# A change to a kernel

A Trainium2 kernel in raw Bass. Each change is traced through the code before it is run; then its result is given, and at the end why.

## The inputs

From the reference program:

~~~python
D_MODEL = 1024
BATCH = 1
SEQ = 512
DEPTH = 2
EPS = 1e-6
ROPE_THETA = 10000.0
NEG = -1e30
TINY = 1e-30
Q_BLOCK = 128
NSA_HEADS = 8
NSA_KV_GROUPS = 2
NSA_HEAD_DIM = 64
CMP_BLOCK = 32
CMP_STRIDE = 16
CMP_HIDDEN = 4 * NSA_HEAD_DIM
SLC_BLOCK = 64
SLC_TOPK = 16
N_LOCAL_FORCED = 2
FORCE_BONUS = 1e4
SLC_Q_BLOCK = 64
WINDOW = 512
MLA_HEADS = 8
MLA_Q_LORA = 256
MLA_KV_LORA = 128
MLA_NOPE = 64
MLA_ROPE = 32
MLA_V = 64
D_FF = 4 * D_MODEL
NSA_Q_COLS = NSA_HEADS * NSA_HEAD_DIM
NSA_KV_COLS = 2 * NSA_KV_GROUPS * NSA_HEAD_DIM
NSA_GATE_COLS = 3 * NSA_HEADS
IN_SPLITS = (NSA_Q_COLS, NSA_KV_COLS, NSA_KV_COLS, NSA_KV_COLS, NSA_GATE_COLS,
             MLA_Q_LORA, MLA_KV_LORA, MLA_ROPE, D_MODEL, D_MODEL)
IN_COLS = sum(IN_SPLITS)
kernel_name = 'hybrid_nsa_mla_gated_block'
_gather_bg = jax.vmap(jax.vmap(lambda t, i: t[i]))
_drawn_inputs = setup_inputs
def setup_inputs(seed: int = 0) -> dict:
    key = jax.random.key(seed)
    ks = jax.random.split(key, 20)
    L = DEPTH
    hd = NSA_HEAD_DIM
    def nrm(k, shape, scale):
        return jax.random.normal(k, shape, jnp.float32) * scale
    def gain(k, shape):
        return 1.0 + nrm(k, shape, 0.02)
    return {
        'x': nrm(ks[0], (BATCH, SEQ, D_MODEL), 1.0),
        'attn_norm': gain(ks[1], (L, D_MODEL)),
        'w_in': nrm(ks[2], (L, D_MODEL, IN_COLS), D_MODEL ** -0.5),
        'cmp_pe': nrm(ks[3], (L, 2, CMP_BLOCK, hd), 0.1),
        'cmp_w1': nrm(ks[4], (L, 2, CMP_BLOCK * hd, CMP_HIDDEN), (CMP_BLOCK * hd) ** -0.5),
        'cmp_w2': nrm(ks[5], (L, 2, CMP_HIDDEN, hd), CMP_HIDDEN ** -0.5),
        'nsa_w_o': nrm(ks[6], (L, NSA_Q_COLS, D_MODEL), NSA_Q_COLS ** -0.5),
        'mla_q_norm': gain(ks[7], (L, MLA_Q_LORA)),
        'mla_kv_norm': gain(ks[8], (L, MLA_KV_LORA)),
        'mla_w_uq': nrm(ks[9], (L, MLA_Q_LORA, MLA_HEADS * (MLA_NOPE + MLA_ROPE)), MLA_Q_LORA ** -0.5),
        'mla_w_ukv': nrm(ks[10], (L, MLA_KV_LORA, MLA_HEADS * (MLA_NOPE + MLA_V)), MLA_KV_LORA ** -0.5),
        'mla_w_o': nrm(ks[11], (L, MLA_HEADS * MLA_V, D_MODEL), (MLA_HEADS * MLA_V) ** -0.5),
        'w_out': nrm(ks[12], (L, D_MODEL, D_MODEL), D_MODEL ** -0.5),
        'mlp_norm': gain(ks[13], (L, D_MODEL)),
        'w_up': nrm(ks[14], (L, D_MODEL, D_FF), D_MODEL ** -0.5),
        'w_down': nrm(ks[15], (L, D_FF, D_MODEL), D_FF ** -0.5),
        'final_norm': gain(ks[16], (D_MODEL,)),
    }
def setup_inputs(seed=0):
    import zlib
    import numpy as np
    out = dict(_drawn_inputs(seed))
    spreads = {}
    factors = {'attn_norm': 8.0,
     'cmp_pe': 2.711,
     'mla_q_norm': 8.0,
     'mla_kv_norm': 8.0,
     'final_norm': 2.846}
    for name, (base, spread) in spreads.items():
        noise = np.random.default_rng([zlib.crc32(name.encode()), seed]).standard_normal(out[name].shape)
        drawn = base * np.exp(spread * noise) if base else spread * noise
        out[name] = jnp.asarray(drawn.astype(out[name].dtype))
    for name, factor in factors.items():
        out[name] = (out[name] * factor).astype(out[name].dtype)
    return out
~~~

## The kernel

This version passes the check below. Parts that the changes do not touch are left out, as marked.

~~~python
from contextlib import ExitStack
import concourse.bass as bass
from concourse import mybir
F32 = mybir.dt.float32
R32 = mybir.dt.float32r
BF16 = mybir.dt.bfloat16
ACT = mybir.ActivationFunctionType
ALU = mybir.AluOpType
AX = mybir.AxisListType
P = 128
L = 2
S = 512
D = 1024
KT = D // P
QT = S // P
HD = 64
HEADS = 8
PAIRS = HEADS // 2
N_CMP = (S - 32) // 16 + 1
NC = 32
# ... lines 21 to 32 left out
UNIT = {item: u for u, item in enumerate(UNITS)}
# ... lines 34 to 42 left out
SN = {u: n for n, u in enumerate(SMALL)}
BN = {u: b for b, u in enumerate(BIG)}
NS, NB = len(SMALL), len(BIG)
# ... lines 46 to 53 left out
NSA_JOBS = [(t, e, br, qt) for t in range(PAIRS) for e in range(2) for br in range(2) for qt in reversed(range(QT))]
MLA_JOBS = [(t, e, 0, qt) for t in range(PAIRS) for e in range(2) for qt in reversed(range(QT))]
JOBS = NSA_JOBS + MLA_JOBS
NJ, NSA_NJ = len(JOBS), len(NSA_JOBS)
# ... lines 58 to 65 left out
PROB_ROWS = [0, 1, 2, 3, 6]
PIECES = 4
FIRST_STEPS = [0, 0, 1, 1, 2, 3, 4, 5, 6, 7, 8, 9]
# ... lines 69 to 71 left out
for n in range(len(DURING) * PIECES):
    at = FIRST_STEPS[n] if n < 3 * PIECES else 11 + (n - 3 * PIECES) * 4 // 3
    FILL[at].append((DURING[n // PIECES], n % PIECES))
for item, steps in ((("MLA", 1), (65, 66, 67, 71)), (("MLA", 2), (73, 74, 75, 78)), (("WA", 0), (76, 77, 79, 80)),
                    (("MLA", 3), (81, 82, 83, 86)), (("WA", 1), (84, 85, 87, 88)), (("WA", 2), (90, 91, 93, 94)),
                    (("WA", 3), (96, 97, 98, 99))):
# ... lines 78 to 139 left out
class Chain:
    def __init__(self, eng, sem):
        self.eng, self.sem, self.n = eng, sem, 0
    def restart(self):
        self.eng.sem_clear(self.sem)
        self.n = 0
    def mark(self, ins):
        ins.then_inc(self.sem, 1)
        self.n += 1
    def wait(self):
        self.eng.wait_ge(self.sem, self.n)
def build(nc, units, units_n, params, x_in, tables, cf32, cmasks, gates_dram, out):
    ctx = ExitStack()
    with ctx:
        def sb(name, shape, dt):
            return ctx.enter_context(nc.sbuf_tensor(name, shape, dt))
        def bank(name):
            return ctx.enter_context(nc.psum_tensor(name, [P, 512], F32))
        def sem(name):
            return ctx.enter_context(nc.semaphore(name))
# ... lines 160 to 168 left out
        with nc.sbuf_tensor("narrow", [P, 2, 2, 1024], R32) as narrow:
# ... lines 170 to 174 left out
        F = sb("F", [P, 8, S], F32)
# ... lines 176 to 190 left out
        nmx = sb("nmx", [P, 4], F32)
        sums = sb("sums", [P, 4], F32)
        rsum = sb("rsum", [P, 8], F32)
        QS = area[:, 0:4096].rearrange("p (h n) -> p h n", h=HEADS)
        KN = area[:, 4096:8192].rearrange("p (g b c n) -> p b g c n", b=2, g=2, c=2)
        VN = area[:, 8192:10240].rearrange("p (t b g n) -> p t b g n", t=QT, b=2, g=2)
# ... lines 197 to 204 left out
        kcmp = area_b[:, S + PT_STEP:S + PT_STEP + 4 * NC].rearrange("p (c n) -> p c n", c=2)
        HV = area_b[:, 4352:5376].rearrange("p (c j g n) -> p c j g n", c=2, j=2, g=2)
        ident, mask01 = constf[:, 0, :], constf[:, 1, :].rearrange("p (q n) -> p q n", q=QT)
        identb, causal = constb[:, 0, :], constb[:, 1, :]
# ... lines 209 to 211 left out
        G = [bank("G0"), bank("G1")]
        SB = [bank("S0"), bank("S1")]
        TP = [bank("T0"), bank("T1")]
        O = [bank("O0"), bank("O1")]
        PS = G + TP + O
# ... lines 217 to 222 stand in the diff
        def wslot(u):
            return narrow[:, SN[u] % 2] if u in SN else wsplit[:, BN[u] % 2]
        def staged(u):
            return stage_n[:, SN[u] % 2, :] if u in SN else stage[:, BN[u] % 2, :]
        def split_begins(eng, l, u, f=0):
# ... lines 228 to 246 left out
        def b_tile(m):
            return (SB + TP)[m % 4]
        def pt_view(slot, c, qt):
            if qt < 3:
                t = PT[:, slot, c, 0:QT * PT_STEP].rearrange("p (k n) -> p k n", n=PT_STEP)
                return t[:, 0:qt + 1, qt * P:(qt + 1) * P]
            t = PT[:, slot, c, P:P + QT * PT_STEP].rearrange("p (k n) -> p k n", n=PT_STEP)
            return t[:, 0:QT, 2 * P:3 * P]
        def tp_view(i, qt):
            return TP[i][:, 0:(qt + 1) * P].rearrange("p (k n) -> p k n", n=P)
        def closes(j):
            t, e, br, qt = JOBS[j]
            if qt > 0 or (j < NSA_NJ and br == 0):
# ... lines 260 to 269 stand in the diff
        late_gate = [E[:, 2, :], E[:, 3, :], F[:, 1, :], F[:, 2, :], F[:, 3, :], F[:, 0, :]]
        def late_gate_here(eng, l, m):
            eng.wait_ge(s_gld[m % 6], l * (32 if m % 6 < 2 else 16) + 16 * (m // 6 + 1))
        def prob(j, w):
            return F[:, PROB_ROWS[j % len(PROB_ROWS)], 0:w]
        s_const, s_init = sems("s_const", "s_init")
        s_params = sem("s_params")
        s_x = sems("s_x0", "s_x1", "s_x2", "s_x3")
        s_w = sems("s_w0", "s_w1")
        s_wn = sems("s_wn0", "s_wn1")
        s_whi, s_whin = sems("s_whi", "s_whin")
        s_wlon = sems("s_wlon0", "s_wlon1")
        s_wlo = sems("s_wlo0", "s_wlo1")
        s_wused = sem("s_wused")
        s_first = sem("s_first")
# ... lines 285 to 291 stand in the diff
        s_cosd, s_rot, s_roped = sems("s_cosd", "s_rot", "s_roped")
        s_rhi, s_rlo, s_kl = sems("s_rhi", "s_rlo", "s_kl")
        s_vhi, s_vlo = sems("s_vhi", "s_vlo")
        s_cc, s_tb, s_tbhi, s_tblo = sems("s_cc", "s_tb", "s_tbhi", "s_tblo")
        s_tgT, s_tg, s_gt = sems("s_tgT", "s_tg", "s_gt")
        s_pe1, s_swap, s_kpe = sems("s_pe1", "s_swap", "s_kpe")
        s_csq, s_cms, s_crms, s_cdiag, s_cspread = sems("s_csq", "s_cms", "s_crms", "s_cdiag", "s_cspread")
        s_cf, s_chi, s_clo = sems("s_cf", "s_chi", "s_clo")
        s_ty = sem("s_ty")
        s_gst = sems("s_gst0", "s_gst1")
        s_ald = sems("s_ald0", "s_ald1")
        s_gld = sems("s_gld0", "s_gld1", "s_gld2", "s_gld3", "s_gld4", "s_gld5")
        s_hcp, s_hsum, s_ht, s_hs = sems("s_hcp", "s_hsum", "s_ht", "s_hs")
        s_hT, s_hThi = sems("s_hT", "s_hThi")
        s_kchi = sem("s_kchi")
        s_cs, s_cmax, s_cexp, s_cw = sems("s_cs", "s_cmax", "s_cexp", "s_cw")
        s_cT, s_cThi = sems("s_cT", "s_cThi")
        s_scores, s_max, s_exp, s_rsum, s_scl = sems("s_scores", "s_max", "s_exp", "s_rsum", "s_scl")
        s_trans, s_phi, s_plo = sems("s_trans", "s_phi", "s_plo")
        s_pv = sem("s_pv")
        s_ohi, s_ofree, s_olo = sems("s_ohi", "s_ofree", "s_olo")
        s_mready, s_mhi, s_mlo = sems("s_mready", "s_mhi", "s_mlo")
        s_mab, s_mg, s_mghi, s_mglo = sems("s_mab", "s_mg", "s_mghi", "s_mglo")
        s_hsq, s_hhi, s_hlo = sems("s_hsq", "s_hhi", "s_hlo")
        s_fin, s_out = sems("s_fin", "s_out")
        s_stand = sem("s_stand")
        s_carry = sem("s_carry")
        s_dvec = sem("s_dvec")
# ... lines 320 to 358 left out
        def _(pool):
# ... lines 360 to 367 left out
            with pool.Fori(0, L) as l:
                def key_rest(br):
                    pool.wait_ge(s_rhi, l * 6 + (br + 1))
# ... lines 371 to 376 left out
                def scale(j):
                    pool.wait_ge(s_rsum, l * (NJ // 2) + (j // 2 + 1))
                    pool.sem_inc(s_stand, 1)
                    t, e, br, qt = JOBS[j]
                    p, col = prob(j, (qt + 1) * P), (1 + br) * HEADS + 2 * t + e
                    pool.tensor_scalar(p, p, rsum[:, j % 8:j % 8 + 1], gt[:, qt, col:col + 1] if j < NSA_NJ else 1.0,
                                       ALU.mult, ALU.mult).then_inc(s_scl, 1)
# ... lines 384 to 387 left out
                def store_gate(i):
                    pool.wait_ge(s_ty, l * NGATE + (i + 1))
                    pool.sem_inc(s_stand, 1)
                    pool.dma_start(gates_dram[i], Y[:, i % 2, :]).then_inc(s_gst[i % 2], 16)
                def output_rest(n, scaled):
                    half_ = slice(64 * (n % 2), 64 * (n % 2) + 64)
                    pool.wait_ge(s_scl, l * NJ + scaled)
# ... lines 395 to 398 left out
                def mla_key_rest(p, scaled):
                    pool.wait_ge(s_scl, l * NJ + scaled)
# ... lines 401 to 410 left out
                def load_gate(m):
# ... lines 412 to 416 left out
                    pool.sem_inc(s_stand, 1)
                    pool.dma_start(E[:, 2 + m % 2, :], gates_dram[m]).then_inc(s_ald[m % 2], 16)
                def load_late_gate(m):
# ... lines 420 to 422 left out
                    elif m < 6:
                        pool.wait_ge(s_plo, l * NJ + LATE_ROW[m])
                    else:
                        pool.wait_ge(s_mab, l * KT + (m - 5))
                    pool.sem_inc(s_stand, 1)
# ... lines 428 to 472 left out
        def _(act):
            def split_hi(l, u, f=0):
                split_begins(act, l, u, f)
                act.activation(wslot(u)[:, 0, :], staged(u), ACT.Copy).then_inc(s_whin if u in SN else s_whi, 1)
            def square(n, m, x_ready, gain):
# ... lines 478 to 481 left out
                act.activation(xg[:, 0, m, :], x[:, m, :], ACT.Copy, scale=gain).then_inc(s_xhi, 1)
            def root(n):
                act.wait_ge(s_ms, n + 1)
                act.activation(rc[:, 1, :], SB[1][:, 0:QT], ACT.Sqrt, scale=1.0 / D, bias=eps).then_inc(s_rms, 1)
            def spread(n):
                act.wait_ge(s_spread, n + 1)
                act.activation(rs[:, :], SB[0][:, :], ACT.Copy).then_inc(s_rs, 1)
            for i in range(4):
                act.dma_start(x[:, 2 * i:2 * i + 2, :], x_in[:, 2 * i:2 * i + 2, :]).then_inc(s_x[i], 16)
            act.wait_ge(s_eps, 1)
# ... lines 492 to 497 left out
            with act.Fori(0, L) as l:
# ... lines 499 to 508 left out
                def q_hi(t):
# ... lines 510 to 512 left out
                    act.activation(QS[64:128, 2 * t + 1, :], q[64:128], ACT.Copy, scale=NSA_SCALE).then_inc(s_rhi, 1)
                def k_hi(br):
                    act.wait_ge(s_roped, l * 7 + (2 + br))
# ... lines 516 to 520 left out
                def v_hi():
                    act.wait_ge(s_rs, l * 2 + 1)
                    act.wait_ge(s_wused, l * NU + (UNIT["V", 1] + 1 + WUSED0))
                    for tt in range(QT):
                        src = SB[tt // 2][:, 256 * (tt % 2):256 * (tt % 2) + 256].rearrange("p (a n) -> p a n", n=HD)
                        dst = VN[:, tt, :, :, 0:HD].rearrange("p b g n -> p (b g) n")
# ... lines 527 to 540 left out
                def blocks_hi(kind):
                    act.wait_ge(s_tb, l * 2 + (kind + 1))
                    act.activation(TB[:, kind, :, 0, :], tbf.rearrange("p (j n) -> p j n", j=16), ACT.Copy)\
                        .then_inc(s_tbhi, 1)
                def nsa_gates():
                    act.wait_ge(s_tgT, l + 1)
                    act.activation(gt[:, :, :], g_tile(("GT", 0))[:, 0:QT * 24].rearrange("p (q n) -> p q n", q=QT),
                                   ACT.Tanh, scale=0.5).then_inc(s_tg, 1)
                def swap_key():
                    act.wait_ge(s_pe1, l + 1)
                    act.activation(F[64:96, 6, :], kpe[96:128, :], ACT.Copy)
                    act.activation(F[96:128, 6, :], kpe[64:96, :], ACT.Copy).then_inc(s_swap, 1)
# ... lines 553 to 555 left out
                def c_root():
                    act.wait_ge(s_cms, l + 1)
                    for kind in range(2):
                        ins = act.activation(crc[:, 1, kind, :], g_tile(("CM", 0))[:, QT * kind:QT * kind + QT], ACT.Sqrt,
                                             scale=1.0 / (128 if kind else 256), bias=eps)
                    ins.then_inc(s_crms, 1)
                def c_hi(c):
                    act.wait_ge(s_cf, l * 3 + (c + 1))
# ... lines 564 to 575 stand in the diff
                    if kind == 0:
                        act.activation(HK[:, 0, :, :].rearrange("p j n -> p (j n)"), hT, ACT.Copy, scale=0.5)\
                            .then_inc(s_hThi, 1)
                    else:
                        dst = HV[:, 0, :, :, :].rearrange("p j g (r n) -> p (j g) r n", n=NC)
                        src = hT.rearrange("p (a n) -> p a n", n=NC).unsqueeze(2).broadcast_to([P, 4, 4, NC])
                        act.activation(dst, src, ACT.Copy, scale=0.5).then_inc(s_hThi, 1)
                def kc_hi():
                    act.wait_ge(s_wused, l * NU + (UNIT["W2K", 0] + 1 + WUSED0))
                    act.activation(kcmp[:, 0, :], g_tile(("W2K", 0))[:, 0:64], ACT.Copy).then_inc(s_kchi, 1)
                def vc_hi():
                    act.wait_ge(s_wused, l * NU + (UNIT["W2V", 0] + 1 + WUSED0))
                    for b in range(4):
                        rows = slice(32 * b, 32 * b + 32)
                        src = g_tile(("W2V", 0))[rows, 0:2 * HD].rearrange("p (g n) -> p g n", g=2)
                        ins = act.activation(vblk[rows, :, b, 0:HD], src, ACT.Copy)
                    ins.then_inc(s_kchi, 1)
                def compressed_exp(i):
                    act.wait_ge(s_kpe, l + 1)
                    act.wait_ge(s_cmax, l * 2 + (i + 1))
                    act.activation(E[:, 3 + i, :], F[:, 4 + i, :], ACT.Exp).then_inc(s_cexp, 1)
                def compressed_hi(gr):
                    act.wait_ge(s_cT, l * 2 + (gr + 1))
                    act.activation(pcT[:, gr, 0, :], g_tile(("WT", gr))[:, :], ACT.Copy).then_inc(s_cThi, 1)
                def probs_hi(j):
                    hp, qt = j // QT, JOBS[j][3]
                    act.wait_ge(s_trans, l * NJ + (j + 1))
                    if hp >= 2:
                        act.wait_ge(s_pv, l * NHP + (hp - 1))
                    act.activation(pt_view(hp % 2, 0, qt), tp_view(j % 2, qt), ACT.Copy).then_inc(s_phi, 1)
# ... lines 606 to 612 stand in the diff
                    act.wait_ge(s_pv, l * NHP + (j // QT + 1))
                    if n >= 2:
                        act.wait_ge(s_olo, l * NHEAD + (n - 1))
                    if n == 6:
                        act.wait_ge(s_wused, l * NU + (UNIT["GATE", NGATE - 1] + 1 + WUSED0))
                    act.activation(F[half_, 4, :], O[n % 2][64:128, :], ACT.Copy)
                    act.activation(o_place(n, 0), O[n % 2][0:64, :], ACT.Copy).then_inc(s_ohi, 1)
                def gate_tanh(i):
                    emptied(("GATE", i))
                    act.activation(Y[:, i % 2, :], Y[:, i % 2, :], ACT.Tanh, scale=0.5).then_inc(s_ty, 1)
                def mla_begin(p):
                    act.wait_ge(s_scores, l * NJ + QK_AFTER[p])
                    if p < 2:
                        for e in range(2):
                            ins = act.activation(MK[64:128, p, e, 0, :], kpe[64:128, :], ACT.Copy)
                        ins.then_inc(s_mhi, 1)
                def mla_q(p, e):
                    emptied(("MQ", p, e))
                    act.activation(MQ[:, p % 2, e, 0, :], E[:, e, :], ACT.Copy).then_inc(s_mhi, 1)
                def mla_k(p):
                    act.wait_ge(s_mready, l * 12 + (3 * p + 3))
                    for e in range(2):
                        ins = act.activation(MK[0:64, p % 2, e, 0, :], g_tile(("MK", p, 0))[64 * e:64 * e + 64, :], ACT.Copy)
# ... lines 636 to 732 left out
                for m in range(KT):
# ... lines 734 to 736 left out
                    act.activation(H[:, 0, m, :], F[:, 6 + m % 2, :], ACT.Copy).then_inc(s_mghi, 1)
# ... lines 738 to 760 left out
        def _(dve):
# ... lines 762 to 768 left out
            def norm_sum(n, m, gain):
                dve.wait_ge(s_sq, n * KT + (m + 1))
                if m > 0:
                    if m > 1:
                        dve.wait_ge(s_sqadd, n * KT + m)
                    dve.tensor_tensor(F[:, 2, :], F[:, 2, :], F[:, m % 2, :], ALU.add).then_inc(s_sqadd, 2 if m == 1 else 1)
                dve.wait_ge(s_xhi, n * KT + (m + 1))
                rest(xg[:, 1, m, :], x[:, m, :], gain, xg[:, 0, m, :]).then_inc(s_xlo, 1)
            def norm_diagonals(n):
# ... lines 778 to 781 left out
                dve.tensor_tensor(F[:, 3, :].rearrange("p (q n) -> p q n", q=QT), ident.unsqueeze(1).broadcast_to([P, QT, P]),
                                  rc[:, 0, :].unsqueeze(2).broadcast_to([P, QT, P]), ALU.mult).then_inc(s_diag, 1)
            dve.sem_inc(s_gfree, GFREE0)
            dve.memset(eps, EPS).then_inc(s_eps, 1)
# ... lines 786 to 790 left out
            dve.tensor_copy(constb[:, :, :].rearrange("p c n -> p (c n)"), F[:, 4, 0:3 * P]).then_inc(s_masks, 1)
            with dve.Fori(0, L) as l:
                def evac(tile, unit, dst):
                    dve.wait_ge(s_wused, l * NU + (UNIT[unit] + 1 + WUSED0))
                    dve.tensor_tensor(dst, g_tile(tile)[:, :], rs[:, :], ALU.mult).then_inc(s_gfree, 1)
                def own(item):
                    dve.wait_ge(s_gfree, l * NG + (TILE[item] + 1 + GFREE0))
                def q_lo(t):
# ... lines 799 to 801 left out
                    rest(QS[0:64, 2 * t + 1, :], q[64:128], NSA_SCALE, QS[64:128, 2 * t + 1, :]).then_inc(s_rlo, 1)
                def cosines(r):
# ... lines 804 to 807 left out
                    dve.tensor_tensor(F[:, 2 + r % 2, :], g_tile(ROPED[r])[:, :], cosR, ALU.mult).then_inc(s_cosd, 1)
                def rotated(r):
                    dve.wait_ge(s_rot, l * 7 + (r + 1))
                    dve.tensor_tensor(F[:, r % 2, :], F[:, r % 2, :], sinR, ALU.mult).then_inc(s_gfree, 1)
# ... lines 812 to 818 left out
                    dve.tensor_tensor(F[:, 4 + r % 2, :], F[:, 2 + r % 2, :], F[:, r % 2, :], ALU.add).then_inc(s_roped, 1)
# ... lines 820 to 844 left out
                def key_products():
                    own(("MISC", 0))
                    dve.tensor_tensor(kpe[64:128, :], E[64:128, 5, :], tabM[64:128, :], ALU.mult).then_inc(s_pe1, 1)
                def key_sum():
                    dve.wait_ge(s_swap, l + 1)
                    dve.tensor_tensor(kpe[64:128, :], kpe[64:128, :], F[64:128, 6, :], ALU.add).then_inc(s_kpe, 1)
                def nsa_gates():
                    dve.wait_ge(s_tg, l + 1)
                    dve.tensor_scalar(gt[:, :, :], gt[:, :, :], 0.5, 0.5, ALU.mult, ALU.add).then_inc(s_gfree, 1)
                def c_diagonals():
# ... lines 855 to 857 left out
                    dve.sem_inc(s_gfree, 1)
                    for kind in range(2):
                        ins = dve.tensor_tensor(csq[:, kind, :].rearrange("p (q n) -> p q n", q=QT),
                                                ident.unsqueeze(1).broadcast_to([P, QT, P]),
                                                crc[:, 0, kind, :].unsqueeze(2).broadcast_to([P, QT, P]), ALU.mult)
                    ins.then_inc(s_cdiag, 1)
                def c_norm(c):
                    dve.wait_ge(s_cspread, l * 2 + (c // 2 + 1))
                    gain = par[:, PR_QN + c:PR_QN + c + 1]
                    dve.scalar_tensor_tensor(E[:, c, :], E[:, c, :], gain, g_tile(("CB", c // 2))[:, :],
                                             ALU.mult, ALU.mult).then_inc(s_cf, 1)
                    if c > 0:
                        dve.wait_ge(s_cf, l * 3 + (c + 1))
                        dve.sem_inc(s_gfree, 1)
                def c_lo(c):
# ... lines 873 to 886 stand in the diff
                    if kind == 0:
                        ins = rest(HK[:, 1, :, :].rearrange("p j n -> p (j n)"), hT, 0.5,
                                   HK[:, 0, :, :].rearrange("p j n -> p (j n)"))
                    else:
                        hi = HV[:, 0, :, :, :].rearrange("p j g (r n) -> p (j g) r n", n=NC)
# ... lines 892 to 899 left out
                def vc_lo():
                    dve.wait_ge(s_kchi, l * 2 + 2)
                    for b in range(4):
                        rows = slice(32 * b, 32 * b + 32)
# ... lines 904 to 906 left out
                def compressed_max(i):
# ... lines 908 to 916 left out
                    dve.sem_inc(s_gfree, 1)
                def compressed_weights(i, part):
                    e4 = E[:, 3 + i, :].rearrange("p (q h n) -> p q h n", q=2, h=HEADS)
                    e3 = E[:, 3 + i, :].rearrange("p (a n) -> p a n", n=NC)
                    m4 = mask01[:, 2 * i:2 * i + 2, :].unsqueeze(2).broadcast_to([P, 2, HEADS, NC])
                    tot = small[:, 2 + i, 0:16]
                    if part == 0:
                        dve.wait_ge(s_cexp, l * 2 + (i + 1))
                        chain.mark(dve.tensor_tensor(e4, e4, m4, ALU.mult))
                    elif part == 1:
                        chain.wait()
                        chain.mark(dve.tensor_reduce(tot, e3, AX.X, ALU.add))
# ... lines 929 to 932 left out
                    else:
                        chain.wait()
                        own(("GT", 0))
                        chain.mark(dve.tensor_tensor(tot.rearrange("p (q h) -> p q h", q=2),
                                                     tot.rearrange("p (q h) -> p q h", q=2),
                                                     gt[:, 2 * i:2 * i + 2, 0:HEADS], ALU.mult))
                        chain.wait()
                        dve.tensor_tensor(e3, e3, tot.unsqueeze(2).broadcast_to([P, 16, NC]), ALU.mult).then_inc(s_cw, 1)
                def compressed_lo(gr):
                    dve.wait_ge(s_cThi, l * 2 + (gr + 1))
# ... lines 943 to 953 stand in the diff
                def probs_lo(j):
                    slot, qt = (j // QT) % 2, JOBS[j][3]
                    dve.wait_ge(s_phi, l * NJ + (j + 1))
                    dve.tensor_tensor(pt_view(slot, 1, qt), tp_view(j % 2, qt), pt_view(slot, 0, qt), ALU.subtract)\
                        .then_inc(s_plo, 1)
                def output_lo(n):
                    half_ = slice(64 * (n % 2), 64 * (n % 2) + 64)
                    dve.wait_ge(s_ohi, l * NHEAD + (n + 1))
                    dve.tensor_tensor(F[half_, 5, :], O[n % 2][0:64, :], o_place(n, 0), ALU.subtract)\
                        .then_inc(s_ofree, 1)
                    if n == NHEAD - 1:
                        dve.wait_ge(s_ofree, l * NHEAD + NHEAD)
                        dve.wait_ge(s_olo, l * NHEAD + (NHEAD - 1))
                        dve.tensor_tensor(o_place(n, 1), F[half_, 5, :], F[half_, 4, :], ALU.add).then_inc(s_olo, 1)
                def mla_rotate(p, e):
# ... lines 969 to 971 left out
                    dve.tensor_tensor(E[:, e, :], g_tile(("MQ", p, e))[:, :], tabM, ALU.mult).then_inc(s_gfree, 1)
                def gated_half(m):
# ... lines 974 to 986 left out
                    dve.scalar_tensor_tensor(half_out[m], E[:, 2 + m % 2, :], 1.0, g_tile(("A", m))[:, :], ALU.add,
                                             ALU.mult).then_inc(s_gfree, 1)
# ... lines 989 to 1011 left out
                for u, item in enumerate(PREFIX):
                    name, i = item
                    if u == 0:
                        split_lo(l, BIG[2])
                        dve.wait_ge(s_rs, l * 2 + 1)
                        dve.tensor_tensor(cosR, cosN, rs[:, :], ALU.mult)
                        dve.tensor_tensor(sinR, sinN, rs[:, :], ALU.mult).then_inc(s_tab, 1)
# ... lines 1019 to 1027 left out
                        evac(item, item, E[:, i, :])
                    if name == "MISC":
                        evac(item, item, E[:, 5, :])
                        key_products()
                    if item == ("GATE", 0):
# ... lines 1033 to 1038 stand in the diff
                        evac(item, item, Y[:, i % 2, :])
                    if 0 < u and u in BN and item not in (("GATE", FIRST_GATE - 1), ("VC", 0)):
                        split_lo(l, BIG[BN[u] + 2])
                    if name == "VC":
                        blocks(0)
# ... lines 1044 to 1068 left out
                    if item == ("GATE", 0):
                        split_lo(l, UNIT["W2K", 0])
                        q_lo(3)
                    if item == ("W1", 7):
                        hidden_sum(1)
                        hidden(1)
                    if item in (("GATE", 3), ("GATE", 4)):
# ... lines 1076 to 1081 stand in the diff
                    if i % 2 == 0 and 0 <= i - LAG_SUM < NJ:
                        sums_of(i - LAG_SUM)
                    if 0 <= i - LAG_SPLIT < NJ:
                        probs_lo(i - LAG_SPLIT)
                    if i == 0:
# ... lines 1087 to 1089 left out
                    for t in EMPTY_AT[i]:
# ... lines 1091 to 1093 left out
                        if name == "GATE":
# ... lines 1095 to 1111 left out
                for m in range(KT):
# ... lines 1113 to 1125 left out
                    dve.tensor_tensor(F[:, 6 + m % 2, :], F[:, 4 + m % 2, :], half_out[m], ALU.add).then_inc(s_mg, 1)
# ... lines 1127 to 1147 left out
                def down(f, k, splits=True):
                    dve.wait_ge(s_wused, l * NU + f * U_QUARTER + (U_MLP + KT + k + 1 + WUSED0))
                    dve.tensor_tensor(x[:, k, :], x[:, k, :], last_tile(k)[:, :], ALU.add).then_inc(s_gfree, 1)
# ... lines 1151 to 1163 left out
            for half in range(2):
                q = slice(2 * half, 2 * half + 2)
                dve.tensor_tensor(F[:, 3, 256 * half:256 * half + 256].rearrange("p (q n) -> p q n", q=2),
                                  ident.unsqueeze(1).broadcast_to([P, 2, P]),
                                  rc[:, 0, q].unsqueeze(2).broadcast_to([P, 2, P]), ALU.mult).then_inc(s_diag, 1)
# ... lines 1169 to 1175 left out
            for m in range(KT // 2):
                scaled(m, 1, slice(256, 512)).then_inc(s_fin, 1)
            for m in range(KT // 2, KT):
                scaled(m, 0, slice(0, 256))
                scaled(m, 1, slice(256, 512)).then_inc(s_fin, 1)
        @block.tensor
        def _(pe):
# ... lines 1183 to 1201 left out
            def spread(n):
                pe.wait_ge(s_diag, n + 1)
                pe.matmul(SB[0][:, :], ones[:, :], F[:, 3, :], start=True, stop=True).then_inc(s_spread, 1)
            pe.sem_inc(s_wused, WUSED0)
            with pe.Fori(0, L) as l:
# ... lines 1207 to 1216 left out
                def values_of(hf):
                    u = UNIT["V", hf]
                    unit(u)
                    for tt in range(QT):
                        dst = SB[tt // 2][:, 256 * (tt % 2):256 * (tt % 2) + 256]
                        for k in range(4):
                            a, b = rows(xg, 4 * hf + k), wtile(u, k, 256)
                            cols = slice(tt * P, (tt + 1) * P)
                            pe.matmul(dst, a(0)[:, cols], b(0), start=hf == 0 and k == 0 and tt % 2 == 0, stop=False,
                                      skip_group_check=True)
                            pe.matmul(dst, a(0)[:, cols], b(1), start=False, stop=False, skip_group_check=True)
                            ins = pe.matmul(dst, a(1)[:, cols], b(0), start=False, stop=hf == 1 and k == 3,
                                            skip_group_check=True)
                    ins.then_inc(s_wused, 1)
                def gates_T():
                    free(("GT", 0))
                    pe.wait_ge(s_pe1, l + 1)
                    pe.sem_inc(s_carry, 1)
                    for tt in range(QT):
                        ins = pe.transpose(g_tile(("GT", 0))[:, 24 * tt:24 * tt + 24], E[0:24, 5, tt * P:(tt + 1) * P],
                                           ident[0:24, 0:24])
                    ins.then_inc(s_tgT, 1)
                def hidden(i):
# ... lines 1240 to 1243 left out
                    for c in range(4):
                        j = 4 * (i % 4) + c
                        for b in range(2):
                            ins = pe.matmul(O[kind][:, 0:256], TB[:, kind, j, :, :].rearrange("p c n -> p (c n)"), wtile(u, c, 256)(b),
                                            start=j == 0 and b == 0, stop=j == 15 and b == 1)
                    ins.then_inc(s_wused, 1)
                def hidden_T(kind):
                    free(("HT", kind))
                    pe.wait_ge(s_hs, l * 2 + (kind + 1))
# ... lines 1253 to 1259 stand in the diff
                    free(("W2K", 0))
                    emptied(("HT", 0))
                    for c in range(2):
                        ins = three(g_tile(("W2K", 0))[:, 0:64], wtile(UNIT["W2K", 0], c), lambda b: HK[:, b, c, :],
                                    c == 0, c == 1)
# ... lines 1265 to 1274 left out
                def compressed_scores(i, piece):
                    dst, q2 = g_tile(("CS", i)), piece // 4
                    qt = 2 * i + q2
                    if piece == 0:
                        free(("CS", i))
                        emptied(("W2K", 0))
                        pe.wait_ge(s_masks, 1)
# ... lines 1282 to 1293 left out
                def weights_T(gr):
                    free(("WT", gr))
                    pe.wait_ge(s_cw, l * 2 + 2)
                    for qt in range(QT):
                        cols = (qt % 2) * 256 + gr * P
# ... lines 1299 to 1316 left out
                def gate(i, piece):
                    u, dst = UNIT["GATE", i], g_tile(("GATE", i))[:, :]
# ... lines 1319 to 1325 left out
                def mla(p, piece):
# ... lines 1327 to 1331 left out
                    dst = g_tile(tile_of(("MLA", p), piece))
# ... lines 1333 to 1336 left out
                    elif piece == 2:
                        three(dst[:, :], wtile(u, 4), rows(cn, 2), True, True).then_inc(s_mready, 1)
# ... lines 1339 to 1345 left out
                for item in PREFIX:
# ... lines 1347 to 1350 left out
                    elif name == "W1":
                        hidden(i)
                    elif name == "W2K":
                        compressed_keys()
                    elif name == "W2V":
                        continue
                    elif name == "GATE":
                        gate_ahead(i)
                    elif name == "KC":
# ... lines 1360 to 1363 left out
                    elif name == "VC":
# ... lines 1365 to 1368 left out
                        c_mean_squares()
                    if item == ("MISC", 0):
                        c_spread(0)
                        c_spread(1)
                    if item == ("W1", 3):
# ... lines 1374 to 1412 stand in the diff
                        pe.wait_ge(s_plo, l * NJ + (j - 1))
                    else:
                        pe.wait_ge(s_gfree, l * NG + (LAST_T[j] + 1 + GFREE0))
                    for kt in range(JOBS[j][3] + 1):
                        ins = pe.transpose(TP[j % 2][:, kt * P:(kt + 1) * P], prob(j, S)[:, kt * P:(kt + 1) * P], ident)
                    ins.then_inc(s_trans, 1)
                def values(j):
                    t, e, br, kt = JOBS[j]
                    nsa, slot = j < NSA_NJ, (j // QT) % 2
                    n = (0 if nsa else HEADS) + 2 * t + e
                    dst = O[n % 2]
                    opens = kt == QT - 1 and br == 0
                    pe.wait_ge(s_plo, l * NJ + (j + 1))
                    if opens and n == 1:
                        emptied(("WT", 1))
                    if opens and n >= 2:
                        pe.wait_ge(s_ofree, l * NHEAD + (n - 1))
                    if opens and not nsa and e == 0:
                        emptied(("MV", t, 0))
                    if nsa and br == 1 and kt == 0:
                        gr, b = t // 2, 2 * (t % 2) + e
                        emptied(("WT", gr))
                        for c in range(2):
                            pe.matmul(dst[:, :], vblk[:, gr, b, :], pcT[:, gr, c, :], start=False, stop=False,
                                      skip_group_check=True)
                    v = VN[:, kt, br, t // 2, :] if nsa else MV[t % 2][:, kt, e, :]
                    for c in range(2):
                        ins = pe.matmul(dst[:, kt * P:S], v, PT[:, slot, c, kt * S:(kt + 1) * S - kt * P],
                                        start=opens and c == 0, stop=closes(j) is not None and c == 1,
                                        skip_group_check=True)
# ... lines 1443 to 1549 left out
            for half in range(2):
                cols = slice(256 * half, 256 * half + 256)
# ... lines 1552 to 1554 left out
                pe.matmul(SB[half][:, cols], ones[:, :], F[:, 3, cols], start=True, stop=True).then_inc(s_spread, 1)
# ... lines 1556 to 1559 left out
def _units(w):
# ... lines 1561 to 1564 left out
    for l in range(L):
        wi, w1, w2 = w["w_in"][l], w["cmp_w1"][l], w["cmp_w2"][l]
        def put(u, slab):
            dst = narrow[l * NS + SN[u]] if u in SN else slabs[l * NB + BN[u]]
# ... lines 1569 to 1584 left out
        for kind in range(2):
# ... lines 1586 to 1605 left out
def _params(w):
    import numpy as np
    cols = []
# ... lines 1609 to 1611 left out
        for kind in range(2):
            cols.append(w["cmp_pe"][l, kind].reshape(16, P).T)
    cols.append(w["final_norm"].reshape(-1, P).T)
    return np.ascontiguousarray(np.concatenate(cols, axis=1))
# ... lines 1616 to 1646 left out
    ins = {k: nc.dram_tensor(k, v.shape, mb.dt.from_np(v.dtype), kind="ExternalInput").ap() for k, v in arrays.items()}
# ... lines 1648 to 1652 left out
~~~

## The check

Each version is built for the chip and then run in the instruction-level simulator with its race detector on. The run must end, and the outputs must be finite and agree with the reference within bounds. A version can fail by a data race, a semaphore race, a deadlock, NaN or inf, wrong values, a read of memory that it has not written, or a refusal by the build. The simulator fills memory that was never written with NaN and refuses most reads of bytes that still belong to an earlier tile. The race detector takes semaphore waits and drains, with what follows from them, as order. Queue order serves between TensorE's matmuls and transposes, except in the row-tile case below; on another engine it does not order a compute instruction's write after an earlier compute instruction's read, whatever the distance. It also counts as data races, when nothing orders them, two engines on one PSUM bank and 32-partition quadrant, reads included; two matmuls from different row tiles of one tiling mode into one bank and quadrant; and two Pool instructions in which different Q7 cores both read or both write the same 16 partitions, the cores being counted from each operand's start partition. A wait on an engine's compute instruction covers its earlier compute instructions. Most reads of SBUF or PSUM bytes last written under another tensor's name are refused, padding included.

## Change 1, to the kernel above

~~~diff
--- before.py
+++ after.py
@@ -217,6 +217,8 @@
         def sems(*names):
             return [sem(n) for n in names]
         eps = small[:, 0, 16:17]
+        hid_a, hid_b = F[0:64, 6, 0:256], F[0:64, 6, 256:512]
+        maskrow = F[:, 7, :]
         tbf = E[:, 3:5, :].rearrange("p a n -> p (a n)")
         half_out = [E[:, 4, :], E[:, 5, :], Y[:, 0, :], Y[:, 1, :], rs[:, :], kpe[:, :], E[:, 0, :], E[:, 1, :]]
         final = [F[:, 4, :], F[:, 5, :], F[:, 6, :], F[:, 7, :], F[:, 0, :], F[:, 1, :], Y[:, 0, :], Y[:, 1, :]]
@@ -260,10 +262,7 @@
                 return None
             return (0 if j < NSA_NJ else HEADS) + 2 * t + e
         def score_tile(j):
-            qt = JOBS[j][3]
-            n = 3 * (j // QT) + min(j % QT, 2)
-            at = 2 * P if qt == 0 else 0
-            return SB[n % 2][:, at:at + (qt + 1) * P]
+            return SB[j % 2][:, 0:(JOBS[j][3] + 1) * P]
         def o_place(n, c):
             tile, half = n // 2, slice(64 * (n % 2), 64 * (n % 2) + 64)
             return on[half, c, tile, :] if tile < 3 else xg[half, c, tile, :]
@@ -285,7 +284,8 @@
         s_gfree = sem("s_gfree")
         s_par = sem("s_par")
         s_sq, s_sqadd = sems("s_sq", "s_sqadd")
-        s_eps, s_masks = sems("s_eps", "s_masks")
+        s_eps, s_masks, s_maskrow = sems("s_eps", "s_masks", "s_maskrow")
+        s_mstand = sem("s_mstand")
         s_ms, s_rms, s_rec, s_diag, s_spread, s_rs = sems("s_ms", "s_rms", "s_rec", "s_diag", "s_spread", "s_rs")
         s_tab = sem("s_tab")
         s_xhi, s_xlo = sems("s_xhi", "s_xlo")
@@ -564,12 +564,10 @@
                     act.activation(cn[:, 0, c, :], E[:, c, :], ACT.Copy).then_inc(s_chi, 1)
                 def hidden_copy(kind):
                     act.wait_ge(s_wused, l * NU + (UNIT["W1", 4 * kind + 3] + 1 + WUSED0))
-                    act.activation(F[0:64, 6, 256 * kind:256 * kind + 256], O[kind][64:128, 0:256], ACT.Copy)\
-                        .then_inc(s_hcp, 1)
+                    act.activation(hid_a, O[kind][64:128, 0:256], ACT.Copy).then_inc(s_hcp, 1)
                 def hidden_tanh(kind):
-                    cols = slice(256 * kind, 256 * kind + 256)
                     act.wait_ge(s_hsum, l * 2 + (kind + 1))
-                    act.activation(F[0:64, 6, cols], F[0:64, 7, cols], ACT.Tanh, scale=0.5).then_inc(s_ht, 1)
+                    act.activation(hid_a, hid_b, ACT.Tanh, scale=0.5).then_inc(s_ht, 1)
                 def hidden_hi(kind):
                     act.wait_ge(s_hT, l * 2 + (kind + 1))
                     hT = g_tile(("HT", kind))[:, 0:128]
@@ -606,7 +604,7 @@
                 def exps(i):
                     w = (JOBS[i][3] + 1) * P
                     act.wait_ge(s_max, l * NJ + (i + 1))
-                    act.activation(prob(i, w), score_tile(i), ACT.Exp, bias=nmx[:, i % 4:i % 4 + 1],
+                    act.activation(prob(i, w), prob(i, w), ACT.Exp, bias=nmx[:, i % 4:i % 4 + 1], scale=-1.0,
                                    accum_out=sums[:, i % 4:i % 4 + 1]).then_inc(s_exp, 1)
                 def output_hi(j, n):
                     half_ = slice(64 * (n % 2), 64 * (n % 2) + 64)
@@ -873,14 +871,11 @@
                     dve.wait_ge(s_chi, l * 3 + (c + 1))
                     dve.tensor_tensor(cn[:, 1, c, :], E[:, c, :], cn[:, 0, c, :], ALU.subtract).then_inc(s_clo, 1)
                 def hidden_sum(kind):
-                    cols = slice(256 * kind, 256 * kind + 256)
                     dve.wait_ge(s_hcp, l * 2 + (kind + 1))
-                    dve.tensor_tensor(F[0:64, 7, cols], O[kind][0:64, 0:256], F[0:64, 6, cols], ALU.add).then_inc(s_hsum, 1)
+                    dve.tensor_tensor(hid_b, O[kind][0:64, 0:256], hid_a, ALU.add).then_inc(s_hsum, 1)
                 def hidden(kind):
-                    cols = slice(256 * kind, 256 * kind + 256)
                     dve.wait_ge(s_ht, l * 2 + (kind + 1))
-                    dve.scalar_tensor_tensor(F[0:64, 7, cols], F[0:64, 6, cols], 1.0, F[0:64, 7, cols], ALU.add, ALU.mult)\
-                        .then_inc(s_hs, 1)
+                    dve.scalar_tensor_tensor(hid_b, hid_a, 1.0, hid_b, ALU.add, ALU.mult).then_inc(s_hs, 1)
                 def hidden_lo(kind):
                     dve.wait_ge(s_hThi, l * 2 + (kind + 1))
                     hT = g_tile(("HT", kind))[:, 0:128]
@@ -943,11 +938,11 @@
                     dve.tensor_tensor(pcT[:, gr, 1, :], g_tile(("WT", gr))[:, :], pcT[:, gr, 0, :], ALU.subtract)\
                         .then_inc(s_gfree, 1)
                 def max_of(i):
+                    w = (JOBS[i][3] + 1) * P
                     dve.wait_ge(s_scores, l * NJ + (i + 1))
-                    if JOBS[i][3] == 0:
-                        dve.wait_ge(s_exp, l * NJ + i)
-                    dve.tensor_reduce(nmx[:, i % 4:i % 4 + 1], score_tile(i), AX.X, ALU.max, negate=True)\
-                        .then_inc(s_max, 1)
+                    dve.sem_inc(s_mstand, 1)
+                    dve.tensor_tensor_reduce(prob(i, w), score_tile(i), maskrow[:, S - w:S], -1.0, 1e38, ALU.add, ALU.min,
+                                             nmx[:, i % 4:i % 4 + 1]).then_inc(s_max, 1)
                 def sums_of(j):
                     dve.wait_ge(s_exp, l * NJ + (j + 2))
                     dve.reciprocal(rsum[:, j % 8:j % 8 + 2], sums[:, j % 4:j % 4 + 2]).then_inc(s_rsum, 1)
@@ -1033,6 +1028,9 @@
                         hidden_lo(0)
                     if item == ("GATE", 2):
                         kc_lo()
+                    if item == ("GATE", 1):
+                        dve.memset(maskrow[:, 0:S - P], 0.0)
+                        dve.tensor_copy(maskrow[:, S - P:S], causal).then_inc(s_maskrow, 1)
                     if name == "GATE":
                         if i >= 2:
                             dve.wait_ge(s_gst[i % 2], l * (16 * KT) + 16 * (i // 2))
@@ -1076,6 +1074,7 @@
                         compressed_max(i - 3)
                     for n in SMALL_AT.get(item, []):
                         split_lo(l, SMALL[n])
+                dve.wait_ge(s_maskrow, l + 1)
                 for i in range(STEPS):
                     if i < NJ:
                         max_of(i)
@@ -1253,7 +1252,7 @@
                     pe.sem_inc(s_carry, 1)
                     for c in range(2):
                         ins = pe.transpose(g_tile(("HT", kind))[:, 64 * c:64 * c + 64],
-                                           F[0:64, 7, 256 * kind + P * c:256 * kind + P * c + P], ident[0:64, 0:64])
+                                           hid_b[:, P * c:P * c + P], ident[0:64, 0:64])
                     ins.then_inc(s_hT, 1)
                 def compressed_keys():
                     unit(UNIT["W2K", 0])
@@ -1374,39 +1373,28 @@
                         gates_T()
                     if item == ("GATE", 0):
                         hidden_T(0)
-                def products(i, opens):
+                def products(i):
                     t, e, br, qt = JOBS[i]
                     w = (qt + 1) * P
                     dst = score_tile(i)
                     if i < NSA_NJ:
                         for c in range(2):
-                            pe.matmul(dst, QS[:, 2 * t + e, qt * P:w], KN[:, br, t // 2, c, 0:w],
-                                      start=opens and c == 0, stop=False, skip_group_check=True)
+                            ins = pe.matmul(dst, QS[:, 2 * t + e, qt * P:w], KN[:, br, t // 2, c, 0:w],
+                                            start=c == 0, stop=c == 1, skip_group_check=True)
                     else:
                         a, b = lambda c: MQ[:, t % 2, e, c, qt * P:w], lambda c: MK[:, t % 2, e, c, 0:w]
-                        pe.matmul(dst, a(0), b(0), start=opens, stop=False, skip_group_check=True)
+                        pe.matmul(dst, a(0), b(0), start=True, stop=False, skip_group_check=True)
                         pe.matmul(dst, a(0), b(1), start=False, stop=False, skip_group_check=True)
-                        pe.matmul(dst, a(1), b(0), start=False, stop=False, skip_group_check=True)
+                        ins = pe.matmul(dst, a(1), b(0), start=False, stop=True, skip_group_check=True)
+                    return ins
                 def scores(i):
                     t, e, br, qt = JOBS[i]
-                    if qt == 0:
-                        return
-                    if i % QT == 0 and i > 0:
-                        pe.wait_ge(s_exp, l * NJ + (i - 2))
-                    elif i >= 2:
-                        pe.wait_ge(s_exp, l * NJ + (i - 1))
+                    if i >= 2:
+                        pe.wait_ge(s_max, l * NJ + (i - 1))
                     if i >= NSA_NJ and qt == QT - 1:
                         pe.wait_ge(s_mlo, l * NMLO + (MLO["MQ", t, e] + 1))
                         emptied(("MK", t, 0))
-                    products(i, True)
-                    if qt > 1:
-                        pe.matmul(score_tile(i)[:, qt * P:qt * P + P], identb, causal, start=False, stop=True,
-                                  skip_group_check=True).then_inc(s_scores, 1)
-                    else:
-                        products(i + 1, False)
-                        bank = SB[(3 * (i // QT) + 2) % 2]
-                        pe.matmul(bank[:, P:3 * P], identb, causal.unsqueeze(1).broadcast_to([P, 2, P]), start=False,
-                                  stop=True, skip_group_check=True).then_inc(s_scores, 2)
+                    products(i).then_inc(s_scores, 1)
                 def turn(j):
                     pe.wait_ge(s_scl, l * NJ + (j + 1))
                     if j >= 2:
~~~

### Trace

1. The diff, in order.
 - New views: `hid_a`, `hid_b` (both in F row 6, partitions 0-63) and `maskrow` (F row 7).
 - `score_tile(j)` becomes `SB[j % 2]` from column 0.
 - New semaphores `s_maskrow` and `s_mstand`.
 - The hidden copy, tanh, sum and product of both kinds use `hid_a`/`hid_b`, without a column per kind.
 - `exps` reads and writes `prob(i, w)`, scale -1.0.
 - `max_of` becomes `tensor_tensor_reduce` from the bank plus `maskrow` into `prob` and `nmx`; its `s_exp` wait at qt == 0 goes.
 - At `("GATE", 1)` VectorE fills `maskrow`; `s_maskrow` is waited on before the job loop.
 - `hidden_T` reads `hid_b`.
 - `products`/`scores`: one job per bank, no mask matmul, `s_scores` +1 each, and the bank wait is `s_max` instead of `s_exp`.

2. Arithmetic. `(score + maskrow) * -1.0` goes to `prob`; min with start 1e38 gives `nmx` = -max. `exps` computes exp(-prob + nmx) = exp(score + mask - max), as before. A masked entry is about +1e30 in `prob`, below 1e38, and its exponential is 0. The Trainium skill does not say in which order this call applies its scale; the arguments agree with exps' `scale=-1.0` and with the dropped `negate=True`.

3. Mask columns. `maskrow` is 0 in 0:384 and `causal` in 384:512. For qt=3, w=512, the slice is 0:512 and the last 128 columns are the diagonal tile. For qt=0, w=128, the slice is 384:512, all diagonal. The old matmul of `identb` with `causal` added the same values at `qt * P:qt * P + P`. Values match.

4. Does each layer find the mask written? `F[:, 6 + m % 2, :]` overwrites row 7 later in the layer, but the fill is inside `Fori` and increments once per layer, against `wait_ge(s_maskrow, l + 1)`. The copy's increment also covers the earlier memset. In layer 1 the fill lands far behind ACT's reads of row 7 for H; the layer's norm and evacuations lie between. Among printed lines nothing else touches row 7 during the jobs: `PROB_ROWS` is 0,1,2,3,6, outputs use 4 and 5, late gates 0-3. Left-out lines, such as most of `mla_rotate`, cannot be checked.

5. Is VectorE's read of `causal` ordered after its own `constb` write? Only PE waits on `s_masks` in print. At `("GATE", 0)`, however, `hidden_lo(0)` waits on `s_hThi`, set by ACT after `s_hT`, set by PE after `s_hs`, set by VectorE's `hidden(0)`. That instruction follows the `constb` copy, so the copy is covered before GATE 1.

6. Operands: `max_of` has one PSUM input and one SBUF input and writes fp32 to SBUF. VectorE may take one PSUM tensor. All start at partition 0, so no quadrant trouble. ACT's in-place exp is ordinary.

7. Score banks. Job 0 uses SB0, job 1 SB1; job 2 waits `s_max >= 1`, which is max_of(0), the only remaining reader of SB0. Middle, i=50: `s_max >= 49`, max_of(48). Last, i=95: `s_max >= 94`, max_of(93). ACT no longer reads SB in the jobs, so `s_exp` is not needed for the bank. Each group opens with start at its first matmul, and no other group shares its bank. After the jobs, `turn(95)` waits on `s_scl`, which follows `s_rsum`, `s_exp` and `s_max`; SB is released.

8. Counts. The old code gave +1, +1, +2 per four jobs; the new gives +1 four times, 96 per layer. `max_of` still waits `l * NJ + (i + 1)`. `mla_begin` waits for a job count in `QK_AFTER`, whose meaning stands, though a qt=0 job now reports one step later. Could that close a cycle? scores(i) itself needs `s_max`, which needs earlier scores, and at the first job of each MLA head also `s_mlo` and `emptied(("MK", t, 0))`; the ACT loop is left out, so placement cannot be fully tested.

9. The removed waits also protected `nmx`. max_of(i) overwrites column i % 4, read by exps(i-4), so `s_exp >= i-3` is needed. VectorE's own order: `sums_of(i - LAG_SUM)` runs at even i. Its columns `j % 8:j % 8 + 2` and `j // 2 + 1` need even j, so LAG_SUM is even; 0 would wait for an exp whose max is not issued. With 2, step i-2 waits `s_exp >= i-2` before an even max_of(i), and step i-1 waits `s_exp >= i-1` before an odd one. Both exceed i-3. At i=4, step 2 waited for 2, against a need of 1. The constant itself is left out; a value of 4 would also strain `sums`, whose column i % 4 exps(i) overwrites.

10. `sums` then: exps(i) waits `s_max` at i+1, which with LAG_SUM 2 covers sums_of(i-4) at step i-2. Unchanged.

11. New writer of `prob`: max_of(i) overwrites the row of job i-5, last read by PE's turn(i-5). VectorE waits on `s_scores` for job i, which covers every PE instruction before scores(i). So turn(i-5) must be issued before scores(i), a lag of four steps or less. The lag is left out. Formerly exps(i), in the same rows, hung on `s_max` and so on the same `s_scores`, at qt=0 even on a count issued one step earlier. The new write is behind PE's own scores(i), so nothing printed shows the cover lost. Turn is behind Pool's `scale`, so that is covered too.

12. First prob writes: rows 0-3 held rope temporaries of VectorE. max_of(0) waits on scores(0), which PE issues after the prefix including compressed work that waited on later VectorE increments; the `s_maskrow` wait also covers VectorE up to GATE 1. Row 6, job 4: PE's transposes of `hid_b` precede scores(4). `swap_key` uses partitions 64-127 of row 6, apart from `hid_a`/`hid_b`.

13. Sharing `hid_a`/`hid_b` between kinds. hidden_copy(1) overwrites `hid_a`, read by hidden(0). It waits on `s_wused` of `("W1", 7)`. If GATE 0 precedes W1 7 in the prefix, PE's hidden_T(0) had waited on `s_hs`, and that cover reaches ACT. hidden_sum(1) overwrites `hid_b`, read by hidden_T(0): it waits on `s_hcp`, after W1 7, after those transposes. Is the order so? The unit list is left out, but GATE 0 carries hidden_T(0), and the W1 7 block stands after the GATE 0 block; this supports the order without proving it. Within a kind, `s_hcp`, `s_hsum`, `s_ht`, `s_hs` link each step.

14. Weighing. No printed line gives a failure. The riskiest new access is VectorE's write of `prob(i, w)` over the row of job i-5, with `dve.wait_ge(s_scores, l * NJ + (i + 1))` closing it if the turn lag is at most four; next come the shared hidden buffers, which rest on `act.wait_ge(s_wused, ...("W1", 4 * kind + 3)...)`. If something fails, a data race at one of these is likeliest. The forecast is a pass.

Verdict before the run: it passes the check (chance of passing: 79 in 100).

### Result

The version passed the check. It also gave the right result on a Trainium2 chip.

## Why change 1 passed

A near version failed with a data race:

~~~text
PsumBankConflict: PSUM bank conflict (core 0): DVE READ(S0) and the earlier PE WRITE(S0) both use PSUM bank 2, partitions 0-31, and nothing orders them: the earlier instruction is PE instruction #701 and engine DVE is only synchronized with PE instructions through #699.
Prior Instruction I-6825 :  PE Matmult out=[dt.float32@S0_set+256:[[512, 128], [1, 128]]] in=[dt.float32r@area_set+4608:[[10240, 128], [1, 128]], dt.float32r@area_set:[[10240, 128], [1, 128]]] start_tensor_calc=False stop_tensor_calc=True tile_size=(128, 128) tile_position=(0, 0)  update:S[s_scores]++1
[cut]
~~~

From that version to this one (the hunks that bear on the fault; one other is left out):

~~~diff
--- before.py
+++ after.py
@@ -263,8 +263,5 @@
             return (0 if j < NSA_NJ else HEADS) + 2 * t + e
         def score_tile(j):
-            qt = JOBS[j][3]
-            n = 3 * (j // QT) + min(j % QT, 2)
-            at = 2 * P if qt == 0 else 0
-            return SB[n % 2][:, at:at + (qt + 1) * P]
+            return SB[j % 2][:, 0:(JOBS[j][3] + 1) * P]
         def o_place(n, c):
             tile, half = n // 2, slice(64 * (n % 2), 64 * (n % 2) + 64)
@@ -1381,5 +1374,5 @@
                     if item == ("GATE", 0):
                         hidden_T(0)
-                def products(i, opens):
+                def products(i):
                     t, e, br, qt = JOBS[i]
                     w = (qt + 1) * P
@@ -1388,25 +1381,19 @@
                         for c in range(2):
                             ins = pe.matmul(dst, QS[:, 2 * t + e, qt * P:w], KN[:, br, t // 2, c, 0:w],
-                                            start=opens and c == 0, stop=c == 1, skip_group_check=True)
+                                            start=c == 0, stop=c == 1, skip_group_check=True)
                     else:
                         a, b = lambda c: MQ[:, t % 2, e, c, qt * P:w], lambda c: MK[:, t % 2, e, c, 0:w]
-                        pe.matmul(dst, a(0), b(0), start=opens, stop=False, skip_group_check=True)
+                        pe.matmul(dst, a(0), b(0), start=True, stop=False, skip_group_check=True)
                         pe.matmul(dst, a(0), b(1), start=False, stop=False, skip_group_check=True)
                         ins = pe.matmul(dst, a(1), b(0), start=False, stop=True, skip_group_check=True)
-                    ins.then_inc(s_scores, 1)
+                    return ins
                 def scores(i):
                     t, e, br, qt = JOBS[i]
-                    if qt == 0:
-                        return
-                    if i % QT == 0 and i > 0:
-                        pe.wait_ge(s_max, l * NJ + (i - 2))
-                    elif i >= 2:
+                    if i >= 2:
                         pe.wait_ge(s_max, l * NJ + (i - 1))
                     if i >= NSA_NJ and qt == QT - 1:
                         pe.wait_ge(s_mlo, l * NMLO + (MLO["MQ", t, e] + 1))
                         emptied(("MK", t, 0))
-                    products(i, True)
-                    if qt == 1:
-                        products(i + 1, False)
+                    products(i).then_inc(s_scores, 1)
                 def turn(j):
                     pe.wait_ge(s_scl, l * NJ + (j + 1))
~~~

The easiest place to break is the score bank. VectorE reads `score_tile(i)` in `max_of(i)` while TensorE may already be producing the next job. Here `return SB[j % 2][:, 0:(JOBS[j][3] + 1) * P]` gives neighbouring jobs different banks. `pe.wait_ge(s_max, l * NJ + (i - 1))` holds job i until `max_of(i - 2)` has left its bank.

The near version kept jobs qt=1 and qt=0 in one bank, through `n = 3 * (j // QT) + min(j % QT, 2)`, but incremented `s_scores` after each job's products. The qt=1 increment released VectorE while `products(i + 1, False)` still wrote that bank. The message fits: a PE write to S0 at +256, 128 wide, the qt=0 place; VectorE synchronized only through #699, the writer being #701. #699 is likely job 2's last matmul, and the read likely `max_of(2)`; the message does not name the read's job.

The passing kernel before the change shared the bank too, but released both jobs together with `.then_inc(s_scores, 2)` after the last write. Its `s_exp` wait in `max_of` applied only at qt=0, after the qt=1 read; whether the near version kept that wait is not printed, and in that place it could not guard the qt=1 read.

The message supplies the deciding rule: an unordered VectorE read and TensorE write in one bank and quadrant conflict, even in different columns. The PSUM page says the same of the chip.

The trace in hindsight. The forecast was right. Step 7 decided it: one job per bank, job 2 waiting for `s_max >= 1`, job 95 for 94, and no other group in the bank. That is the place where the near version failed, though step 14 ranked the `prob` write as riskiest. Steps 8, 9 and 11 rested on left-out loops and lags, step 13 on the left-out unit order, and step 2 on the call's argument order. The pass settles for this version, under the checker, that these hide no race, cycle or wrong value. The correct chip result supports the arithmetic of step 2.

To carry over. When a change moves a semaphore increment from the end of a group of matmuls to each part, check that no later part writes the same PSUM bank and quadrant while the released engine reads, even in other columns.
